# A change to a kernel

A Trainium2 kernel in Tile for eight cores. Each change is traced through the code before it is run; then its result is given, and at the end why.

## The inputs

From the reference program:

~~~python
D_MODEL = 1024
BATCH = 1
SEQ = 1024
DEPTH = 1
HEAD_DIM = D_MODEL // 16
ATTN_HEADS = 8
ATTN_KV_HEADS = 2
ATTN_GROUP = ATTN_HEADS // ATTN_KV_HEADS
ATTN_WIDTH = ATTN_HEADS * HEAD_DIM
KV_WIDTH = ATTN_KV_HEADS * HEAD_DIM
WINDOW = 128
BLOCK = 128
ROPE_THETA = 10000.0
POOL_WINDOWS = (2, 4, 8, 16)
POOL_GROUPS = 4
POOL_WIDTH = D_MODEL - ATTN_WIDTH
POOL_CH = POOL_WIDTH // POOL_GROUPS
MIX_WIDTH = ATTN_WIDTH + POOL_WIDTH
IN_WIDTH = ATTN_WIDTH + 2 * KV_WIDTH + POOL_WIDTH
PEER_HEADS = 8
PEER_N_KEYS = 128
PEER_N_EXPERTS = PEER_N_KEYS * PEER_N_KEYS
PEER_TOPK = 16
PEER_QDIM = 256
PEER_HALF = PEER_QDIM // 2
PEER_CHUNK = 128
DEEPNORM_ALPHA = (2.0 * DEPTH) ** 0.25
DEEPNORM_BETA = (8.0 * DEPTH) ** -0.25
LN_EPS = 1e-5
kernel_name = "hybrid_swa_sink_pool_peer_deepnorm_adaln"
_drawn_inputs = setup_float32
def setup_float32(seed: int = 0) -> dict:
    key = jax.random.key(0)
    ks = jax.random.split(key, 20)
    def nrm(k, shape, s):
        return jax.random.normal(k, shape, jnp.float32) * s
    col_scale = jnp.concatenate([
        jnp.ones((ATTN_WIDTH + KV_WIDTH,), jnp.float32),
        jnp.full((KV_WIDTH + POOL_WIDTH,), DEEPNORM_BETA, jnp.float32)])
    return {
        "x": nrm(ks[0], (BATCH, SEQ, D_MODEL), 1.0),
        "c": nrm(ks[1], (BATCH, D_MODEL), 1.0),
        "w_ada": nrm(ks[2], (DEPTH, D_MODEL, 6 * D_MODEL), 0.1 * D_MODEL ** -0.5),
        "b_ada": nrm(ks[3], (DEPTH, 6 * D_MODEL), 0.02),
        "w_in": nrm(ks[4], (DEPTH, D_MODEL, IN_WIDTH), D_MODEL ** -0.5) * col_scale,
        "attn_sinks": nrm(ks[5], (DEPTH, ATTN_HEADS), 1.0),
        "w_pool": nrm(ks[6], (DEPTH, POOL_GROUPS, POOL_CH, POOL_CH), POOL_CH ** -0.5),
        "pool_scale": 1.0 + nrm(ks[7], (DEPTH, POOL_WIDTH), 0.02),
        "w_out": nrm(ks[8], (DEPTH, MIX_WIDTH, D_MODEL), DEEPNORM_BETA * MIX_WIDTH ** -0.5),
        "ln1_g": 1.0 + nrm(ks[9], (DEPTH, D_MODEL), 0.02),
        "ln1_b": nrm(ks[10], (DEPTH, D_MODEL), 0.02),
        "w_pq": nrm(ks[11], (DEPTH, D_MODEL, PEER_HEADS * PEER_QDIM), D_MODEL ** -0.5),
        "peer_k1": nrm(ks[12], (DEPTH, PEER_N_KEYS, PEER_HALF), PEER_HALF ** -0.5),
        "peer_k2": nrm(ks[13], (DEPTH, PEER_N_KEYS, PEER_HALF), PEER_HALF ** -0.5),
        "peer_u": nrm(ks[14], (DEPTH, PEER_N_EXPERTS, D_MODEL), D_MODEL ** -0.5),
        "peer_v": nrm(ks[15], (DEPTH, PEER_N_EXPERTS, D_MODEL), DEEPNORM_BETA),
        "ln2_g": 1.0 + nrm(ks[16], (DEPTH, D_MODEL), 0.02),
        "ln2_b": nrm(ks[17], (DEPTH, D_MODEL), 0.02),
    }
def setup_float32(seed=0):
    import zlib
    import numpy as np
    out = dict(_drawn_inputs(seed))
    spreads = {}
    factors = {'attn_sinks': 8.0, 'pool_scale': 3.447, 'ln2_g': 2.86, 'ln2_b': 2.874}
    for name, (base, spread) in spreads.items():
        noise = np.random.default_rng([zlib.crc32(name.encode()), seed]).standard_normal(out[name].shape)
        drawn = base * np.exp(spread * noise) if base else spread * noise
        out[name] = __import__('jax').numpy.asarray(drawn.astype(out[name].dtype))
    for name, factor in factors.items():
        out[name] = (out[name] * factor).astype(out[name].dtype)
    return out
def setup_inputs():
    return {k: jnp.asarray(v).astype(jnp.bfloat16) for k, v in setup_float32(0).items()}
~~~

## The kernel

This version passes the check below. Lines that stand in the diff are not repeated here, as marked.

~~~python
import ml_dtypes
import numpy as np
import concourse.bass as bass
from concourse import mybir
BF = mybir.dt.bfloat16
HF = mybir.dt.float16
F32 = mybir.dt.float32
U16 = mybir.dt.uint16
ALU = mybir.AluOpType
ACTF = mybir.ActivationFunctionType
AX = mybir.AxisListType
GROUPS = [list(range(8))]
ALL = ("core_a", "core_b", "hbm")
ALPHA = 2.0 ** 0.25
EPS = 1e-5
NEG = -3.0e38
CAND = [(0, 1, 16), (1, 1, 8), (2, 2, 5), (4, 4, 3), (8, 8, 1)]
NCAND = sum(a * b for _, a, b in CAND)
def input_shard_spec():
    return {
        "w_ada": (None, None, ALL),
        "b_ada": (None, ALL),
        "peer_u": (None, ALL, None),
        "peer_v": (None, ALL, None),
    }
def _constants():
    ident = np.eye(128, dtype=np.float32)
    iota = np.broadcast_to(np.arange(128, dtype=np.float32), (128, 128))
    sel = np.zeros((2, 128, 32), np.float32)
    for i in range(2):
# ... lines 31 to 39 stand in the diff
        s = np.arange(256)[None, :]
        rel = q + 128 - s
        valid = (rel >= 0) & (rel < 128) & ((core > 0) | (s >= 128))
        cb[core, :, 0:256] = np.where(valid, 0.0, -1e30)
        for g, w in enumerate((2, 4, 8, 16)):
            for kb in range(2):
                src = np.arange(128)[:, None] + (kb - 1) * 128
                t = np.arange(128)[None, :]
                pos_t = t + core * 128
                cnt = np.minimum(pos_t + 1, w).astype(np.float32)
                inside = (src <= t) & (src > t - w) & (src + core * 128 >= 0)
                band = np.where(inside, 1.0 / cnt, 0.0) - (src == t)
                o = 256 + (g * 2 + kb) * 128
                cb[core, :, o : o + 128] = band
        cb[core, :, 1280:1408] = ident
# ... lines 55 to 60 stand in the diff
        cf[core, :, 0:256] = np.cos(ang)
        cf[core, :, 256:512] = np.sin(ang) * sign
        cf[core, :, 512:640] = ident
    return cb.astype(ml_dtypes.bfloat16), cf
def kernel(tc, ins, outs):
    nc = tc.nc
# ... lines 67 to 76 stand in the diff
        nc.allow_low_precision("bf16 operands with fp32 accumulation"),
        tc.sbuf_pool(name="big", bufs=1) as big,
        tc.sbuf_pool(name="keep", bufs=1) as keep,
        tc.psum_pool(name="ps", bufs=1) as ps,
    ):
        def at(off, shape, dt, name):
            return big.tile(shape, dt, name=name, offset=off)
        def pg():
            return ps.tile([128, 512], F32, name="pg", tag="pg", bufs=4)
        def ph():
            return ps.tile([128, 512], F32, name="ph", tag="ph", bufs=2)
# ... lines 88 to 94 stand in the diff
        o = VR
        cf = at(o, [128, 640], F32, "cf"); o += 2560
        xo = at(o, [128, 1024], BF, "xo"); o += 2048
        xp = at(o, [128, 1024], BF, "xp"); o += 2048
# ... lines 99 to 122 stand in the diff
        nc.sync.dma_start(out=vrows[16:20], in_=ins["pool_scale"][0].rearrange("(a b) -> a b", a=4))
        nc.sync.dma_start(out=sink_[:], in_=ins["attn_sinks"][0:1, :].to_broadcast((128, 8)))
        nc.sync.dma_start(out=w_pool[:], in_=ins["w_pool"][0].rearrange("g c e -> c g e"))
        nc.sync.dma_start(out=kk[:, 0], in_=ins["peer_k1"][0])
# ... lines 127 to 140 stand in the diff
        nc.gpsimd.tensor_copy(out=identh[:], in_=ident)
        one = keep.tile([1, 128], HF, name="one")
        nc.vector.memset(one[:], 1.0)
        mhalf = keep.tile([128, 1], F32, name="mhalf")
        nc.gpsimd.memset(mhalf[:], -0.5)
        nc.scalar.preload_act_table_set("natural_log_exp_and_others")
        pt = ptr()
        nc.tensor.transpose(pt[:, 0:8], c_rows[:], ident[0:8, 0:8])
        cT = keep.tile([128, 8], F32, name="cT")
        sc = keep.tile([128, 8], HF, name="sc")
        ec = keep.tile([128, 8], F32, name="ec")
        nc.vector.tensor_copy(out=cT[:], in_=pt[:, 0:8])
        nc.scalar.activation(ec[:], cT[:], ACTF.Exp, scale=-1.0)
        nc.vector.tensor_scalar(out=ec[:], in0=ec[:], scalar1=1.0, scalar2=None, op0=ALU.add)
        nc.vector.reciprocal(ec[:], ec[:])
        nc.vector.tensor_tensor(out=sc[:], in0=cT[:], in1=ec[:], op=ALU.mult)
        mod_mine = keep.tile([1, 768], HF, name="mod_mine")
        for n0, nn in ((0, 512), (512, 256)):
            pm = pg()
            for a in range(8):
                nc.tensor.matmul(pm[0:1, 0:nn], lhsT=sc[:, a : a + 1], rhs=w_ada[:, a, n0 : n0 + nn],
                                 start=(a == 0), stop=(a == 7))
            nc.vector.tensor_tensor(out=mod_mine[:, n0 : n0 + nn], in0=pm[0:1, 0:nn], in1=b_row[:, n0 : n0 + nn], op=ALU.add)
        with tc.collective(replica_groups=GROUPS, shared_outs=[mod_all[:]], sems=1, stream="mod") as cc:
            (recv,) = cc.sems
            inc = cc.remote_dma_broadcast_einops(mod_all[:], mod_mine[:], remote_sem=recv, repeat="R p f -> S p R f")
            cc.wait_inc(recv, inc, acquire=[mod_all[:]])
        mod_row = mod_all[:].rearrange("p r f -> p (r f)")
        xT_at = o
        xT = at(o, [128, 8, 256], HF, "xT"); o += 4096
        hT = at(o, [128, 8, 256], HF, "hT"); o += 4096
        for b, src in enumerate((xp, xo)):
            pt = ptr()
# ... lines 174 to 188 stand in the diff
        nc.vector.tensor_copy(out=vT[:], in_=pt[:, 0:20])
        kT = keep.tile([128, 2, 128], BF, name="kT")
        pt = ptr()
        for i in range(2):
            nc.tensor.transpose(pt[:, i * 128 : (i + 1) * 128], kk[:, i], ident)
        nc.vector.tensor_copy(out=kT[:], in_=pt[:, 0:256].rearrange("p (i k) -> p i k", i=2))
        nc.vector.tensor_copy(out=identf[:], in_=cf[:, 512:640])
        modT = keep.tile([128, 4, 8], F32, name="modT")
        pm = pg()
        for k, base in enumerate((0, 1024, 3072, 4096)):
            for a in range(8):
                nc.tensor.matmul(pm[:, k * 8 + a : k * 8 + a + 1], lhsT=mod_row[0:1, base + a * 128 : base + (a + 1) * 128],
                                 rhs=one[0:1, 0:1], start=True, stop=True)
        pmv = pm[:, 0:32].rearrange("p (k a) -> p k a", k=4)
        nc.vector.tensor_copy(out=modT[:, 0:4:2], in_=pmv[:, 0:4:2])
        nc.vector.tensor_scalar(out=modT[:, 1:4:2], in0=pmv[:, 1:4:2], scalar1=1.0, scalar2=None, op0=ALU.add)
        for a in range(8):
            if a % 2 == 0:
                nc.vector.tensor_scalar(out=hT[:, a], in0=xT[:, a], scalar1=modT[:, 1, a : a + 1], scalar2=modT[:, 0, a : a + 1],
                                        op0=ALU.mult, op1=ALU.add)
            else:
                nc.scalar.activation(hT[:, a], xT[:, a], ACTF.Identity, bias=modT[:, 0, a : a + 1], scale=modT[:, 1, a : a + 1])
        cosb, sinb = cf[:, 0:256], cf[:, 256:512]
        qT = at(o, [128, 4, 128], HF, "qT"); o += 1024
        kTt = at(o, [128, 2, 256], HF, "kTt"); o += 1024
        ra = at(o, [128, 512], HF, "ra"); o += 1024
# ... lines 215 to 234 stand in the diff
        nc.vector.tensor_tensor(out=v4(ra[:]), in0=v4(pq[:]), in1=bc(cosb[:, 128:256], 4), op=ALU.mult)
# ... lines 236 to 242 stand in the diff
                nc.tensor.matmul(pv[:, 0:128], lhsT=hT[:, a, b * 128 : (b + 1) * 128], rhs=w_in[:, a, 640:768], start=(a == 0), stop=(a == 7))
            for a in range(8):
# ... lines 245 to 251 stand in the diff
        assert o <= WR
        mx = keep.tile([128, 8], F32, name="mx")
        nm = keep.tile([128, 8], F32, name="nm")
# ... lines 255 to 288 stand in the diff
        nc.vector.tensor_copy(out=mixT[:, 0:4], in_=v4(po[:]))
        pd = keep.tile([128, 4, 128], HF, name="pd")
        pw = ph()
        for g in range(4):
            for b in range(2):
                nc.tensor.matmul(pw[:, g * 128 : (g + 1) * 128], lhsT=pp[:, b, g * 128 : (g + 1) * 128],
                                 rhs=cb[:, 256 + (g * 2 + b) * 128 : 256 + (g * 2 + b + 1) * 128], start=(b == 0), stop=(b == 1))
        nc.scalar.copy(out=pd[:], in_=v4(pw[:]))
        py = ph()
# ... lines 298 to 310 stand in the diff
        mv = keep.tile([128, 2], F32, name="mv")
        for n in range(2):
            pmx = pg()
            for m in range(8):
                nc.tensor.matmul(pmx[:], lhsT=mixT[:, m], rhs=w_out[:, m, n * 512 : (n + 1) * 512], start=(m == 0), stop=(m == 7))
            sl = slice(n * 512, (n + 1) * 512)
            nc.vector.tensor_tensor(out=zt[:, sl], in0=pmx[:], in1=g1b[:, sl], op=ALU.mult)
            nc.vector.scalar_tensor_tensor(out=z[:, sl], in0=xo[:, sl], scalar=ALPHA, in1=zt[:, sl], op0=ALU.mult, op1=ALU.add)
            nc.vector.bn_stats(out=st[:, n], in_=z[:, sl])
        nc.vector.bn_aggr(out=mv[:], in_=st[:].rearrange("p a b -> p (a b)"))
        nc.vector.tensor_scalar(out=mv[:, 1:2], in0=mv[:, 1:2], scalar1=EPS, scalar2=None, op0=ALU.add)
        nc.gpsimd.tensor_tensor(out=mv[:, 1:2], in0=mv[:, 1:2], in1=mhalf[:], op=ALU.pow)
        zn = keep.tile([128, 1024], HF, name="zn")
        A2 = keep.tile([128, 8], F32, name="A2")
        B2 = keep.tile([128, 8], F32, name="B2")
        nc.vector.tensor_tensor(out=A2[:], in0=vT[:, 0:8], in1=modT[:, 3], op=ALU.mult)
        nc.vector.tensor_tensor(out=B2[:], in0=vT[:, 8:16], in1=modT[:, 3], op=ALU.mult)
        nc.vector.tensor_tensor(out=B2[:], in0=B2[:], in1=modT[:, 2], op=ALU.add)
        h2 = keep.tile([128, 8, 128], HF, name="h2")
        h2all = at(HR, [128, 8, 8, 128], HF, "h2all")
# ... lines 331 to 337 stand in the diff
                if a % 2 == 0:
                    nc.vector.tensor_scalar(out=h2[:, aa], in0=pt[:, a * 128 : (a + 1) * 128], scalar1=A2[:, aa : aa + 1],
                                            scalar2=B2[:, aa : aa + 1], op0=ALU.mult, op1=ALU.add)
                else:
                    nc.scalar.activation(h2[:, aa], pt[:, a * 128 : (a + 1) * 128], ACTF.Identity, bias=B2[:, aa : aa + 1], scale=A2[:, aa : aa + 1])
        with tc.collective(replica_groups=GROUPS, shared_outs=[h2all[:]], sems=1, stream="h2") as cc:
            (recv,) = cc.sems
# ... lines 345 to 363 stand in the diff
        cmb = at(o, [128, 8, NCAND], F32, "cmb"); o += 8 * NCAND * 4
        cm2 = at(o, [128, 8, NCAND], F32, "cm2"); o += 8 * NCAND * 4
        c16 = at(o, [128, 8, 16], F32, "c16"); o += 512
        ex = at(o, [128, 8, 16], F32, "ex"); o += 512
        rows = at(o, [128, 3, 8, 16], F32, "rows"); o += 1536
        sm = at(o, [128, 4, 8], F32, "sm"); o += 128
        wk = [at(o + 512 * i, [128, 128], F32, "wk%d" % i) for i in range(4)]; o += 2048
        k1T, k2T = kT[:, 0], kT[:, 1]
        for grp in range(4):
            pq4 = pg()
            for i in range(4):
                m = grp * 4 + i
                for a in range(8):
                    nc.tensor.matmul(pq4[:, i * 128 : (i + 1) * 128], lhsT=w_pq[:, a, m * 128 : (m + 1) * 128], rhs=h2[:, a],
                                     start=(a == 0), stop=(a == 7))
            pv4 = pq4[:].rearrange("p (h s t) -> p s h t", h=2, s=2)
            nc.scalar.copy(out=q1T[:, grp * 2 : grp * 2 + 2], in_=pv4[:, 0])
            nc.scalar.copy(out=q2T[:, :, grp * 2 : grp * 2 + 2].rearrange("p t h -> p h t"), in_=pv4[:, 1])
        for hg in range(4):
            psc = pg()
            for i in range(2):
                h = hg * 2 + i
                nc.tensor.matmul(psc[:, (2 * i) * 128 : (2 * i + 1) * 128], lhsT=q1T[:, h], rhs=k1T, start=True, stop=True)
                nc.tensor.matmul(psc[:, (2 * i + 1) * 128 : (2 * i + 2) * 128], lhsT=q2T[:, :, h], rhs=k2T, start=True, stop=True)
            for i in range(2):
                h = hg * 2 + i
                for half, vx in ((0, v1), (1, v2)):
                    sc_ = psc[:, (2 * i + half) * 128 : (2 * i + half + 1) * 128]
                    w = wk[2 * (h % 2) + half]
                    nc.vector.max(out=vx[:, h, 0:8], in_=sc_)
                    nc.vector.match_replace(out=w[:], in_to_replace=vx[:, h, 0:8], in_values=sc_, imm_value=NEG)
                    nc.vector.max(out=vx[:, h, 8:16], in_=w[:])
                    if half == 0:
                        nc.vector.max_index(out=i1[:, h, 0:8], in_max=vx[:, h, 0:8], in_values=sc_)
                        nc.vector.max_index(out=i1[:, h, 8:16], in_max=vx[:, h, 8:16], in_values=w[:])
        off = 0
        for i0, ni, nj in CAND:
            nc.vector.tensor_tensor(out=cmb[:, :, off : off + ni * nj].rearrange("p h (i j) -> p h i j", j=nj),
                                    in0=v1[:, :, i0 : i0 + ni].unsqueeze(3).to_broadcast((128, 8, ni, nj)),
                                    in1=v2[:, :, 0:nj].unsqueeze(2).to_broadcast((128, 8, ni, nj)), op=ALU.add)
            off += ni * nj
        for h in range(8):
            nc.vector.max(out=c16[:, h, 0:8], in_=cmb[:, h])
            nc.vector.match_replace(out=cm2[:, h], in_to_replace=c16[:, h, 0:8], in_values=cmb[:, h], imm_value=NEG)
            nc.vector.max(out=c16[:, h, 8:16], in_=cm2[:, h])
        b16 = lambda t: t.unsqueeze(2).to_broadcast((128, 8, 16))
        nc.vector.tensor_tensor(out=ex[:], in0=c16[:], in1=b16(c16[:, :, 0]), op=ALU.subtract)
        nc.scalar.activation(ex[:], ex[:], ACTF.Exp)
        nc.vector.tensor_reduce(out=sm[:, 0], in_=ex[:], axis=AX.X, op=ALU.add)
        nc.scalar.activation(sm[:, 0], sm[:, 0], ACTF.Ln)
        nc.vector.tensor_tensor(out=sm[:, 0], in0=sm[:, 0], in1=c16[:, :, 0], op=ALU.add)
        ab = at(o, [128, 2, 8, 2], F32, "ab"); o += 128
        for i, vx in enumerate((v1, v2)):
            nc.vector.scalar_tensor_tensor(out=ab[:, i], in0=vx[:, :, 0:16:15], scalar=-1.0, in1=vx[:, :, 0:16:15], op0=ALU.mult, op1=ALU.max)
        nc.vector.tensor_tensor(out=ab[:, 0], in0=ab[:, 0], in1=ab[:, 1], op=ALU.add)
        nc.vector.tensor_tensor(out=sm[:, 1], in0=ab[:, 0, :, 0], in1=ab[:, 0, :, 1], op=ALU.add)
        nc.vector.scalar_tensor_tensor(out=sm[:, 1], in0=sm[:, 1], scalar=-(2.0 ** -21), in1=c16[:, :, 15], op0=ALU.mult, op1=ALU.add)
        nc.vector.tensor_copy(out=rows[:, 0], in_=i1[:])
        nc.vector.tensor_tensor(out=rows[:, 1], in0=v1[:], in1=b16(sm[:, 0]), op=ALU.subtract)
        nc.vector.tensor_tensor(out=rows[:, 2], in0=b16(sm[:, 1]), in1=v1[:], op=ALU.subtract)
        i1T = keep.tile([128, 128], HF, name="i1T")
        biasT = keep.tile([128, 128], F32, name="biasT")
        thrT = keep.tile([128, 128], F32, name="thrT")
        prt = ptr(F32)
        for i in range(3):
            nc.tensor.transpose(prt[:, i * 128 : (i + 1) * 128], rows[:, i].rearrange("p h i -> p (h i)"), identf[:])
# ... lines 430 to 477 stand in the diff
        for j in range(4):
            part = at(UT + 8 * KB + (j % 2) * 4 * KB, [128, 2, 1024], HF, "part%d" % j)
            got = at(UT + 16 * KB + (j % 3) * 4 * KB, [128, 2, 1024], HF, "got%d" % j)
            for i in range(2):
                t0 = (2 * j + i) * 16
# ... lines 483 to 489 stand in the diff
                        nc.tensor.matmul(pox[:], lhsT=act[:, k].rearrange("p r t -> p (r t)"), rhs=vw[:, k, n * 512 : (n + 1) * 512],
                                         start=(k == 0), stop=(k == 15))
                nc.vector.tensor_copy(out=part[:, i, 0:512], in_=po0[:])
                nc.scalar.copy(out=part[:, i, 512:1024], in_=po1[:])
            with tc.collective(replica_groups=GROUPS, shared_outs=[got[:]], sems=1, stream="y%d" % (j % 2)) as cc:
                (recv,) = cc.sems
# ... lines 496 to 503 stand in the diff
                sl = slice(n * 512, (n + 1) * 512)
                pred = ph()
                for i in range(2):
                    nc.tensor.matmul(pred[pr, :], lhsT=cb[:, 1536 + 32 * i : 1568 + 32 * i], rhs=got[:, i, sl], start=(i == 0), stop=(i == 1),
                                     tile_position=(0, 32 * j))
                nc.vector.tensor_tensor(out=zf[pr, sl], in0=pred[pr, :], in1=g2b[pr, sl], op=ALU.mult)
                nc.vector.scalar_tensor_tensor(out=zf[pr, sl], in0=x1[pr, sl], scalar=ALPHA, in1=zf[pr, sl], op0=ALU.mult, op1=ALU.add)
                nc.vector.bn_stats(out=st2[pr, n], in_=zf[pr, sl])
            nc.vector.bn_aggr(out=mv2[pr], in_=st2[pr].rearrange("p a b -> p (a b)"))
            nc.vector.tensor_scalar(out=mv2[pr, 1:2], in0=mv2[pr, 1:2], scalar1=EPS, scalar2=None, op0=ALU.add)
            nc.gpsimd.tensor_tensor(out=mv2[pr, 1:2], in0=mv2[pr, 1:2], in1=mhalf[pr], op=ALU.pow)
# ... lines 515 to 521 stand in the diff
                cc.wait_inc(recv, inc, acquire=[allx[pr]])
            nc.sync.dma_start(out=out[0].rearrange("(r p) d -> p r d", r=8)[pr], in_=allx[pr])
~~~

## The check

Each version is built for the chip and then run in the instruction-level simulator with its race detector on. The run must end, and the outputs must be finite and agree with the reference within bounds. A version can fail by a data race, a semaphore race, a deadlock, NaN or inf, wrong values, a read of memory that it has not written, or a refusal by the build. The simulator fills memory that was never written with NaN and refuses most reads of bytes that still belong to an earlier tile. Tile gives a tile its slot at its first write; tiles of one tag take their slots in the order in which the code first writes them, while other ready work may be reordered; a deadlock over slots is found when the kernel is built.

## Change 1, to the kernel above

~~~diff
--- before.py
+++ after.py
@@ -31,9 +31,16 @@
         for r in range(8):
             for t in range(16):
                 sel[i, r * 16 + t, i * 16 + t] = 1.0
-    cb = np.zeros((8, 128, 256 + 1024 + 128 + 128 + 64), np.float32)
+    cb = np.zeros((8, 128, 256 + 1024 + 128 + 128 + 64 + 640), np.float32)
     cf = np.zeros((8, 128, 256 + 256 + 128), np.float32)
     q = np.arange(128)[:, None]
+    rot = np.zeros((5, 128, 128), np.float32)
+    for p in range(128):
+        for v in range(2):
+            e = p % 64
+            rot[v, v * 64 + e, p] = 1.0
+            rot[2 + v, v * 64 + (e + 32) % 64, p] = 1.0
+        rot[4, (p // 64) * 64 + (p % 64 + 32) % 64, p] = 1.0
     half = 32
     freqs = (np.float32(10000.0) ** (-np.arange(half, dtype=np.float32) / np.float32(half))).astype(np.float32)
     for core in range(8):
@@ -55,6 +62,7 @@
         cb[core, :, 1408:1536] = iota
         cb[core, :, 1536:1568] = sel[0]
         cb[core, :, 1568:1600] = sel[1]
+        cb[core, :, 1600:2240] = rot.transpose(1, 0, 2).reshape(128, 640)
         pos = np.maximum(np.arange(256) + (core - 1) * 128, 0).astype(np.float32)
         ang = pos[None, :] * np.tile(freqs, 4)[:, None]
         sign = np.where((np.arange(128) % 64) < 32, -1.0, 1.0)[:, None]
@@ -67,10 +75,9 @@
     out = outs[0]
     cb_np, cf_np = _constants()
     cb_d = nc.inline_tensor(cb_np, name="const_bf")
+    ident_d = nc.inline_tensor(np.eye(128, dtype=np.float32).astype(ml_dtypes.bfloat16), name="const_id")
     cf_d = nc.inline_tensor(cf_np, name="const_f32")
     x, c = ins["x"], ins["c"]
-    pid = nc.sync.partition_id()
-    prev = (pid + 7) % 8
     KB = 1024
     with (
         nc.allow_non_contiguous_dma(reason="small vectors and strided weights"),
@@ -88,7 +95,9 @@
         def ptr(dt=BF):
             return ps.tile([128, 512 if dt == F32 else 1024], dt, name="ptr", tag="ptr", bufs=2)
         UT, VR, WR, XR, YR, HR = 0, 32 * KB, 64 * KB, 96 * KB, 128 * KB, 160 * KB
-        cb = keep.tile([128, 1600], BF, name="cb")
+        cb = keep.tile([128, 2240], BF, name="cb")
+        ident_t = keep.tile([128, 128], BF, name="ident_t")
+        ident_ = ident_t[:]
         c_rows = keep.tile([8, 128], BF, name="c_rows")
         vrows = keep.tile([20, 128], BF, name="vrows")
         sink_ = keep.tile([128, 8], BF, name="sink")
@@ -99,24 +108,24 @@
         w_ada = at(XR, [128, 8, 768], BF, "w_ada")
         w_in = at(XR + 12 * KB, [128, 8, 1280], BF, "w_in")
         w_out = at(XR + 32 * KB, [128, 8, 1024], BF, "w_out")
-        w_sw = at(XR + 48 * KB, [128, 8, 512], BF, "w_sw")
-        w_kd = at(XR + 56 * KB, [128, 8, 2, 2, 2, 64], BF, "w_kd")
         mod_all = at(HR, [1, 8, 768], HF, "mod_all")
         w_pool = at(HR + 12 * KB, [128, 4, 128], BF, "w_pool")
         b_row = at(HR + 13 * KB, [1, 768], BF, "b_row")
         kk = at(HR + 15 * KB, [128, 2, 128], BF, "kk")
-        w_pq = at(WR, [128, 8, 2048], BF, "w_pq")
-        nc.sync.dma_start(out=c_rows[:], in_=c[0].rearrange("(a b) -> a b", a=8))
-        nc.sync.dma_start(out=cb[:], in_=cb_d[bass.ds(pid, 1)].rearrange("o p n -> (o p) n"))
+        nc.scalar.dma_start(out=c_rows[:], in_=c[0].rearrange("(a b) -> a b", a=8))
         wa = ins["w_ada"][0].rearrange("(a p) n -> p a n", p=128)
         nc.sync.dma_start(out=w_ada[:, 0:4], in_=wa[:, 0:4])
         nc.sync.dma_start(out=w_ada[:, 4:8], in_=wa[:, 4:8])
-        nc.sync.dma_start(out=b_row[:], in_=ins["b_ada"][:, :])
+        nc.scalar.dma_start(out=b_row[:], in_=ins["b_ada"][:, :])
+        nc.scalar.dma_start(out=ident_, in_=ident_d[:, :])
+        pid = nc.sync.partition_id()
+        prev = (pid + 7) % 8
         nc.sync.dma_start(out=xo[:], in_=x[0, bass.ds(pid * 128, 128), :])
         nc.sync.dma_start(out=xp[:], in_=x[0, bass.ds(prev * 128, 128), :])
         wi = ins["w_in"][0].rearrange("(a p) n -> p a n", p=128)
         nc.sync.dma_start(out=w_in[:, 0:4], in_=wi[:, 0:4])
         nc.sync.dma_start(out=w_in[:, 4:8], in_=wi[:, 4:8])
+        nc.sync.dma_start(out=cb[:], in_=cb_d[bass.ds(pid, 1)].rearrange("o p n -> (o p) n"))
         nc.sync.dma_start(out=cf[:], in_=cf_d[bass.ds(pid, 1)].rearrange("o p n -> (o p) n"))
         nc.sync.dma_start(out=vrows[0:8], in_=ins["ln1_g"][0].rearrange("(a b) -> a b", a=8))
         nc.sync.dma_start(out=vrows[8:16], in_=ins["ln1_b"][0].rearrange("(a b) -> a b", a=8))
@@ -127,14 +136,18 @@
         nc.sync.dma_start(out=kk[:, 1], in_=ins["peer_k2"][0])
         wo = ins["w_out"][0]
         nc.sync.dma_start(out=w_out[:], in_=wo.rearrange("(a p) n -> p a n", p=128))
-        wq = ins["w_pq"][0].rearrange("(a p) n -> p a n", p=128)
+        un = at(WR, [128, 16, 1024], BF, "un")
+        usrc = ins["peer_u"][0].rearrange("(k p) n -> p k n", p=128)
         for i in range(4):
-            nc.sync.dma_start(out=w_pq[:, 2 * i : 2 * i + 2], in_=wq[:, 2 * i : 2 * i + 2])
+            nc.sync.dma_start(out=un[:, 4 * i : 4 * i + 4], in_=usrc[:, 4 * i : 4 * i + 4])
         sink_s = keep.tile([128, 8], F32, name="sink_s")
         sink = sink_s[:]
         nc.vector.tensor_copy(out=sink.rearrange("p (g k) -> p g k", g=2), in_=sink_[:].rearrange("p (k g) -> p g k", g=2))
+        nsink_s = keep.tile([128, 8], F32, name="nsink_s")
+        nsink = nsink_s[:]
+        nc.vector.tensor_scalar(out=nsink, in0=sink, scalar1=-1.0, scalar2=None, op0=ALU.mult)
         mask = cb[:, 0:256]
-        ident = cb[:, 1280:1408]
+        ident = ident_
         iota = cb[:, 1408:1536]
         identf = keep.tile([128, 128], F32, name="identf")
         identh = keep.tile([128, 128], HF, name="identh")
@@ -174,15 +187,6 @@
             for a in range(8):
                 nc.tensor.transpose(pt[:, a * 128 : (a + 1) * 128], src[:, a * 128 : (a + 1) * 128], ident)
             nc.vector.tensor_copy(out=xT[:, :, b * 128 : (b + 1) * 128], in_=pt[:].rearrange("p (a t) -> p a t", a=8))
-        wqk = w_in[:, :, 0:640].rearrange("p a (h s e) -> p a h s e", s=2, e=32)
-        wsv = w_sw[:].rearrange("p a (h s e) -> p a h s e", s=2, e=32)
-        wk_ = w_in[:, :, 512:640].rearrange("p a (v e) -> p a v e", v=2)
-        for u in range(2):
-            nc.vector.tensor_copy(out=w_kd[:, :, 0, :, u], in_=wk_)
-            for s in range(2):
-                nc.gpsimd.tensor_copy(out=w_kd[:, :, 1, :, u, 32 * s : 32 * s + 32], in_=wk_[:, :, :, 32 - 32 * s : 64 - 32 * s])
-        for s in range(2):
-            nc.vector.tensor_copy(out=wsv[:, :, :, s], in_=wqk[:, :, 0:8, 1 - s])
         vT = keep.tile([128, 20], F32, name="vT")
         pt = ptr()
         nc.tensor.transpose(pt[:, 0:20], vrows[:], ident[0:20, 0:20])
@@ -215,20 +219,28 @@
         rb = at(o, [128, 512], HF, "rb"); o += 1024
         rc = at(o, [128, 512], HF, "rc"); o += 1024
         rd = at(o, [128, 512], HF, "rd"); o += 1024
-        pk, pks, pq, pqs = pg(), pg(), pg(), pg()
-        for w, pkx in ((0, pk), (1, pks)):
-            for v in range(2):
-                for a in range(8):
-                    nc.tensor.matmul(pkx[:, v * 256 : (v + 1) * 256], lhsT=w_kd[:, a, w, v].rearrange("p u e -> p (u e)"), rhs=hT[:, a],
-                                     start=(a == 0), stop=(a == 7))
-        for w, pqx in ((w_in, pq), (w_sw, pqs)):
-            for j in range(4):
-                for a in range(8):
-                    nc.tensor.matmul(pqx[:, j * 128 : (j + 1) * 128], lhsT=w[:, a, j * 128 : (j + 1) * 128], rhs=hT[:, a, 128:256],
-                                     start=(a == 0), stop=(a == 7))
         v4 = lambda t: t.rearrange("p (j t) -> p j t", j=4)
         v2_ = lambda t: t.rearrange("p (j t) -> p j t", j=2)
         bc = lambda t, n: t.unsqueeze(1).to_broadcast((128, n, t.shape[-1]))
+        rot = cb[:, 1600:2240].rearrange("p (i n) -> p i n", i=5)
+        kn = at(o, [128, 256], HF, "kn"); o += 512
+        qn = at(o, [128, 512], HF, "qn"); o += 1024
+        pkn = ph()
+        for a in range(8):
+            nc.tensor.matmul(pkn[:, 0:256], lhsT=w_in[:, a, 512:640], rhs=hT[:, a], start=(a == 0), stop=(a == 7))
+        nc.scalar.copy(out=kn[:], in_=pkn[:, 0:256])
+        pq = pg()
+        for j in range(4):
+            for a in range(8):
+                nc.tensor.matmul(pq[:, j * 128 : (j + 1) * 128], lhsT=w_in[:, a, j * 128 : (j + 1) * 128], rhs=hT[:, a, 128:256],
+                                 start=(a == 0), stop=(a == 7))
+        nc.scalar.copy(out=qn[:], in_=pq[:])
+        pk, pks, pqs = pg(), pg(), pg()
+        for v in range(2):
+            nc.tensor.matmul(pk[:, v * 256 : (v + 1) * 256], lhsT=rot[:, v], rhs=kn[:], start=True, stop=True)
+        for v in range(2):
+            nc.tensor.matmul(pks[:, v * 256 : (v + 1) * 256], lhsT=rot[:, 2 + v], rhs=kn[:], start=True, stop=True)
+        nc.tensor.matmul(pqs[:], lhsT=rot[:, 4], rhs=qn[:], start=True, stop=True)
         nc.vector.tensor_tensor(out=v2_(rc[:]), in0=v2_(pk[:]), in1=bc(cosb, 2), op=ALU.mult)
         nc.vector.tensor_tensor(out=v2_(rd[:]), in0=v2_(pks[:]), in1=bc(sinb, 2), op=ALU.mult)
         nc.vector.tensor_tensor(out=kTt[:], in0=v2_(rc[:]), in1=v2_(rd[:]), op=ALU.add)
@@ -236,7 +248,7 @@
         nc.vector.tensor_tensor(out=v4(rb[:]), in0=v4(pqs[:]), in1=bc(sinb[:, 128:256], 4), op=ALU.mult)
         nc.vector.tensor_tensor(out=qT[:], in0=v4(ra[:]), in1=v4(rb[:]), op=ALU.add)
         vv = at(o, [128, 2, 128], HF, "vv"); o += 512
-        pp = at(xT_at, [128, 2, 512], HF, "pp")
+        pp = at(o, [128, 2, 512], HF, "pp"); o += 2048
         for b in range(2):
             pv, pl = ph(), ph()
             for a in range(8):
@@ -245,7 +257,18 @@
                 nc.tensor.matmul(pl[:], lhsT=hT[:, a, b * 128 : (b + 1) * 128], rhs=w_in[:, a, 768:1280], start=(a == 0), stop=(a == 7))
             nc.scalar.copy(out=vv[:, b], in_=pv[:, 0:128])
             nc.scalar.copy(out=pp[:, b], in_=pl[:])
-        P = at(o, [128, 8, 256], HF, "P"); o += 4096
+        g1b = at(YR + 16 * KB, [128, 1024], F32, "g1b")
+        g2b = keep.tile([128, 1024], HF, name="g2b")
+        for dst, base in ((g1b, 2048), (g2b, 5120)):
+            for n in range(2):
+                pgt = ptr(F32)
+                nc.tensor.matmul(pgt[:], lhsT=one[0:1, :], rhs=mod_row[0:1, base + n * 512 : base + (n + 1) * 512], start=True, stop=True)
+                nc.scalar.activation(dst[:, n * 512 : (n + 1) * 512], pgt[:], ACTF.Identity, bias=1.0)
+        w_pq = at(XR, [128, 8, 2048], BF, "w_pq")
+        wq = ins["w_pq"][0].rearrange("(a p) n -> p a n", p=128)
+        for i in range(4):
+            nc.sync.dma_start(out=w_pq[:, 2 * i : 2 * i + 2], in_=wq[:, 2 * i : 2 * i + 2])
+        P = at(xT_at, [128, 8, 256], HF, "P")
         PT = at(o, [128, 4, 512], HF, "PT"); o += 4096
         diag = at(o, [128, 8, 128], HF, "diag"); o += 2048
         mixT = keep.tile([128, 8, 128], HF, name="mixT")
@@ -255,34 +278,37 @@
         rs = keep.tile([128, 8], F32, name="rs")
         es = keep.tile([128, 8], F32, name="es")
         S = []
+        po = ph()
         for b in range(4):
             sp = pg()
+            g, kv = b // 2, b % 2
+            hs = slice(2 * b, 2 * b + 2)
             for i in range(2):
-                g, kv = b // 2, b % 2
                 nc.tensor.matmul(sp[:, i * 256 : (i + 1) * 256], lhsT=ident, rhs=mask, start=True, stop=False, skip_group_check=True)
                 nc.tensor.matmul(sp[:, i * 256 : (i + 1) * 256], lhsT=qT[g * 64 : (g + 1) * 64, 2 * kv + i], rhs=kTt[g * 64 : (g + 1) * 64, kv],
                                  start=False, stop=True, skip_group_check=True)
-            nc.vector.tensor_reduce(out=mx[:, 2 * b : 2 * b + 2], in_=sp[:].rearrange("p (i k) -> p i k", i=2), axis=AX.X, op=ALU.max)
+            nc.vector.tensor_reduce(out=mx[:, hs], in_=sp[:].rearrange("p (i k) -> p i k", i=2), axis=AX.X, op=ALU.max)
+            nc.vector.scalar_tensor_tensor(out=nm[:, hs], in0=mx[:, hs], scalar=-0.125, in1=nsink[:, hs], op0=ALU.mult, op1=ALU.min)
             S.append(sp)
-        nc.vector.scalar_tensor_tensor(out=mx[:], in0=mx[:], scalar=0.125, in1=sink, op0=ALU.mult, op1=ALU.max)
-        nc.vector.tensor_scalar(out=nm[:], in0=mx[:], scalar1=-1.0, scalar2=None, op0=ALU.mult)
-        nc.vector.tensor_tensor(out=es[:], in0=sink, in1=mx[:], op=ALU.subtract)
-        nc.scalar.activation(es[:], es[:], ACTF.Exp)
-        for h in range(8):
-            nc.scalar.activation(P[:, h], S[h // 2][:, (h % 2) * 256 : (h % 2 + 1) * 256], ACTF.Exp,
-                                 bias=nm[:, h : h + 1], scale=0.125, accum_out=rs[:, h : h + 1])
-        nc.vector.tensor_tensor(out=rs[:], in0=rs[:], in1=es[:], op=ALU.add)
-        nc.vector.reciprocal(rs[:], rs[:])
-        nc.vector.tensor_tensor(out=diag[:], in0=bc(ident, 8), in1=rs[:].unsqueeze(2).to_broadcast((128, 8, 128)), op=ALU.mult)
-        po = ph()
+            for i in range(2):
+                h = 2 * b + i
+                nc.scalar.activation(P[:, h], sp[:, i * 256 : (i + 1) * 256], ACTF.Exp,
+                                     bias=nm[:, h : h + 1], scale=0.125, accum_out=rs[:, h : h + 1])
         for b in range(4):
             g, kv = b // 2, b % 2
+            hs = slice(2 * b, 2 * b + 2)
+            nc.gpsimd.tensor_tensor(out=es[:, hs], in0=sink[:, hs], in1=nm[:, hs], op=ALU.add)
+            nc.scalar.activation(es[:, hs], es[:, hs], ACTF.Exp)
+            nc.vector.tensor_tensor(out=rs[:, hs], in0=rs[:, hs], in1=es[:, hs], op=ALU.add)
+            nc.vector.reciprocal(rs[:, hs], rs[:, hs])
+            (nc.gpsimd if b == 0 else nc.vector).tensor_tensor(
+                out=diag[:, hs], in0=bc(ident, 2), in1=rs[:, hs].unsqueeze(2).to_broadcast((128, 2, 128)), op=ALU.mult)
             pt4 = pg()
             for i in range(2):
                 for kb in range(2):
                     nc.tensor.matmul(pt4[:, (kb * 2 + i) * 128 : (kb * 2 + i + 1) * 128], lhsT=P[:, 2 * b + i, kb * 128 : (kb + 1) * 128],
                                      rhs=diag[:, 2 * b + i], start=True, stop=True)
-            (nc.scalar.copy if b % 2 else nc.vector.tensor_copy)(out=PT[:, b], in_=pt4[:])
+            (nc.vector.tensor_copy if b % 2 else nc.scalar.copy)(out=PT[:, b], in_=pt4[:])
             for kb in range(2):
                 nc.tensor.matmul(po[g * 64 : (g + 1) * 64, kv * 256 : (kv + 1) * 256], lhsT=vv[:, kb, kv * 64 : (kv + 1) * 64],
                                  rhs=PT[:, b, kb * 256 : (kb + 1) * 256], start=(kb == 0), stop=(kb == 1))
@@ -298,13 +324,6 @@
         for g in range(4):
             nc.tensor.matmul(py[:, g * 128 : (g + 1) * 128], lhsT=w_pool[:, g], rhs=pd[:, g], start=True, stop=True)
         nc.vector.tensor_tensor(out=mixT[:, 4:8], in0=v4(py[:]), in1=vT[:, 16:20].unsqueeze(2).to_broadcast((128, 4, 128)), op=ALU.mult)
-        g1b = at(XR, [128, 1024], F32, "g1b")
-        g2b = keep.tile([128, 1024], F32, name="g2b")
-        for dst, base in ((g1b, 2048), (g2b, 5120)):
-            for n in range(2):
-                pgt = ph()
-                nc.tensor.matmul(pgt[:], lhsT=one[0:1, :], rhs=mod_row[0:1, base + n * 512 : base + (n + 1) * 512], start=True, stop=True)
-                nc.vector.tensor_scalar(out=dst[:, n * 512 : (n + 1) * 512], in0=pgt[:], scalar1=1.0, scalar2=None, op0=ALU.add)
         z = at(XR + 4 * KB, [128, 1024], F32, "z")
         zt = at(XR + 8 * KB, [128, 1024], F32, "zt")
         st = keep.tile([128, 2, 6], F32, name="st")
@@ -331,7 +350,7 @@
         for n in range(2):
             sl = slice(n * 512, (n + 1) * 512)
             nc.vector.tensor_scalar(out=zn[:, sl], in0=z[:, sl], scalar1=mv[:, 0:1], scalar2=mv[:, 1:2], op0=ALU.subtract, op1=ALU.mult)
-            pt = ptr(HF)
+            pt = ps.tile([128, 1024], HF, name="ph", tag="ph", bufs=2)
             for a in range(4):
                 aa = n * 4 + a
                 nc.tensor.transpose(pt[:, a * 128 : (a + 1) * 128], zn[:, aa * 128 : (aa + 1) * 128], identh[:])
@@ -345,19 +364,15 @@
             inc = cc.remote_dma_broadcast_einops(h2all[:].rearrange("p r a t -> p r (a t)"), h2[:].rearrange("p a t -> p (a t)"),
                                                  remote_sem=recv, repeat="R p f -> S p R f")
             cc.wait_inc(recv, inc, acquire=[h2all[:]])
-        uT = at(UT, [128, 16, 8, 128], BF, "uT")
+        uT = [at(UT + 16 * KB * i, [128, 8, 8, 128], BF, "uT%d" % i) for i in range(2)]
         for k in range(16):
-            ur = keep.tile([128, 1024], BF, name="ur", tag="ur", bufs=2)
-            nc.sync.dma_start(out=ur[:], in_=ins["peer_u"][0, k * 128 : (k + 1) * 128, :])
             pt = ptr()
             for a in range(8):
-                nc.tensor.transpose(pt[:, a * 128 : (a + 1) * 128], ur[:, a * 128 : (a + 1) * 128], ident)
-            (nc.vector.tensor_copy if k % 2 else nc.scalar.copy)(out=uT[:, k], in_=pt[:].rearrange("p (a e) -> p a e", a=8))
-        vw = at(VR, [128, 16, 1024], BF, "vw")
-        vsrc = ins["peer_v"][0].rearrange("(k p) n -> p k n", p=128)
+                nc.tensor.transpose(pt[:, a * 128 : (a + 1) * 128], un[:, k, a * 128 : (a + 1) * 128], ident)
+            (nc.vector.tensor_copy if k % 2 else nc.scalar.copy)(out=uT[k // 8][:, k % 8], in_=pt[:].rearrange("p (a e) -> p a e", a=8))
         o = YR
         q1T = at(o, [128, 8, 128], HF, "q1T"); o += 2048
-        q2T = at(o, [128, 128, 8], HF, "q2T"); o += 2048
+        q2T = keep.tile([128, 128, 8], HF, name="q2T")
         v1 = at(o, [128, 8, 16], F32, "v1"); o += 512
         v2 = at(o, [128, 8, 16], F32, "v2"); o += 512
         i1 = at(o, [128, 8, 16], U16, "i1"); o += 256
@@ -430,48 +445,73 @@
         nc.vector.tensor_copy(out=i1T[:], in_=prt[:, 0:128])
         nc.vector.tensor_copy(out=biasT[:], in_=prt[:, 128:256])
         nc.vector.tensor_copy(out=thrT[:], in_=prt[:, 256:384])
-        gs = at(WR, [128, 8, 16, 128], HF, "gs")
-        for q in range(32):
+        fence = at(VR, [128, 8], HF, "fence")
+        nc.gpsimd.tensor_copy(out=fence[:], in_=h2all[:, 7, 7, 0:8])
+        vw = at(VR, [128, 16, 1024], BF, "vw")
+        vsrc = ins["peer_v"][0].rearrange("(k p) n -> p k n", p=128)
+        for i in range(4):
+            nc.sync.dma_start(out=vw[:, 4 * i : 4 * i + 4], in_=vsrc[:, 4 * i : 4 * i + 4])
+        hid = at(XR, [128, 16, 1024], HF, "hid")
+        gs = [at(WR + 8 * KB * j, [128, 8, 16, 32], HF, "gs%d" % j) for j in range(4)]
+        gr = [at(YR + 8 * KB * j, [128, 8, 16, 32], HF, "gr%d" % j) for j in range(4)]
+        todo = [(k, n, a) for k in range(16) for n in range(2) for a in range(8)]
+        cur = {}
+        def stage1(m, evac):
+            for k, n, a in todo[:m]:
+                if a == 0:
+                    cur["p"] = ph()
+                nc.tensor.matmul(cur["p"][:], lhsT=uT[k // 8][:, k % 8, a], rhs=h2all[:, n * 4 : n * 4 + 4, a], start=(a == 0), stop=(a == 7))
+                if a == 7:
+                    e = evac[(2 * k + n) % len(evac)]
+                    (nc.scalar.copy if e == "A" else nc.vector.tensor_copy)(out=hid[:, k, n * 512 : (n + 1) * 512], in_=cur["p"][:])
+            del todo[:m]
+        psas, Es, As, Bs = {}, {}, {}, {}
+        def replicate(q):
             t0 = q * 4
-            psa = pg()
+            psa = psas[q] = pg()
             qr = keep.tile([128, 4, 8, 16], HF, name="qr", tag="qr", bufs=2)
             nc.gpsimd.tensor_copy(out=qr[:], in_=q2T[:, t0 : t0 + 4].unsqueeze(3).to_broadcast((128, 4, 8, 16)))
             for i in range(4):
                 nc.tensor.matmul(psa[:, i * 128 : (i + 1) * 128],
                                  lhsT=qr[:, i].rearrange("p h j -> p (h j)"), rhs=k2T, start=True, stop=True)
             E = keep.tile([128, 4, 128], HF, name="E", tag="E", bufs=2)
-            B = keep.tile([128, 4, 128], HF, name="B", tag="B", bufs=2)
-            A = keep.tile([128, 4, 128], HF, name="A", tag="A", bufs=2)
+            B = Bs[q] = keep.tile([128, 4, 128], HF, name="B", tag="B", bufs=3)
+            A = As[q] = keep.tile([128, 4, 128], HF, name="A", tag="A", bufs=3)
             tcol = lambda t: t[:, t0 : t0 + 4].unsqueeze(2).to_broadcast((128, 4, 128))
-            nc.vector.tensor_tensor(out=A[:], in0=bc(iota, 4), in1=tcol(i1T), op=ALU.is_equal)
             for i in range(4):
                 nc.scalar.activation(E[:, i], psa[:, i * 128 : (i + 1) * 128], ACTF.Exp, bias=biasT[:, t0 + i : t0 + i + 1])
             nc.vector.tensor_tensor(out=B[:], in0=v4(psa[:]), in1=tcol(thrT), op=ALU.is_ge)
             (nc.gpsimd if q % 2 else nc.vector).tensor_tensor(out=B[:], in0=B[:], in1=E[:], op=ALU.mult)
+            nc.vector.tensor_tensor(out=A[:], in0=bc(iota, 4), in1=tcol(i1T), op=ALU.is_equal)
+        def gate(q):
+            t0 = (q % 8) * 4
             psg = pg()
             for i in range(4):
-                nc.tensor.matmul(psg[:, i * 128 : (i + 1) * 128], lhsT=B[:, i], rhs=A[:, i], start=True, stop=True)
-            nc.scalar.copy(
-                out=gs[:, :, :, t0 : t0 + 4].rearrange("p c k t -> p t (c k)"), in_=v4(psg[:]))
-        gr = at(YR, [128, 8, 16, 128], HF, "gr")
-        with tc.collective(replica_groups=GROUPS, shared_outs=[gr[:]], sems=1, stream="gate") as cc:
-            (recv,) = cc.sems
-            inc = cc.remote_dma_broadcast_einops(gr[:].rearrange("p r k t -> p r (k t)"), gs[:].rearrange("p s k t -> p s (k t)"),
-                                                 remote_sem=recv, rearrange="R p S f -> S p R f")
-            cc.wait_inc(recv, inc, acquire=[gr[:]])
-        hid = at(XR, [128, 16, 1024], HF, "hid")
-        for k in range(16):
-            for n in range(2):
-                phd = ph()
-                for a in range(8):
-                    nc.tensor.matmul(phd[:], lhsT=uT[:, k, a], rhs=h2all[:, n * 4 : n * 4 + 4, a], start=(a == 0), stop=(a == 7))
-                (nc.scalar.copy if (k * 2 + n) % 3 == 0 else nc.vector.tensor_copy)(out=hid[:, k, n * 512 : (n + 1) * 512], in_=phd[:])
-        for i in range(4):
-            nc.sync.dma_start(out=vw[:, 4 * i : 4 * i + 4], in_=vsrc[:, 4 * i : 4 * i + 4])
-        lg = at(WR + 24 * KB, [128, 4, 1024], BF, "lg")
+                nc.tensor.matmul(psg[:, i * 128 : (i + 1) * 128], lhsT=Bs[q][:, i], rhs=As[q][:, i], start=True, stop=True)
+            nc.scalar.copy(out=gs[q // 8][:, :, :, t0 : t0 + 4].rearrange("p c k t -> p t (c k)"), in_=v4(psg[:]))
+        def exchange(j):
+            with tc.collective(replica_groups=GROUPS, shared_outs=[gr[j][:]], sems=1, stream="gate%d" % (j % 2)) as cc:
+                (recv,) = cc.sems
+                inc = cc.remote_dma_broadcast_einops(gr[j][:].rearrange("p r k t -> p r (k t)"), gs[j][:].rearrange("p s k t -> p s (k t)"),
+                                                     remote_sem=recv, rearrange="R p S f -> S p R f")
+                cc.wait_inc(recv, inc, acquire=[gr[j][:]])
+        with tc.manual_schedule(engines={mybir.EngineType.PE}):
+            stage1(80, "A")
+            replicate(0)
+            replicate(1)
+            for q in range(32):
+                stage1(2, "AD")
+                if q + 2 < 32:
+                    replicate(q + 2)
+                stage1(3 + q % 2 if q < 31 else 8, "AD")
+                gate(q)
+                if q % 8 == 7:
+                    exchange(q // 8)
+            stage1(len(todo), "AD")
+        lg = at(HR, [128, 4, 1024], BF, "lg")
         for i, nm_ in enumerate(("ln1_g", "ln1_b", "ln2_g", "ln2_b")):
             nc.sync.dma_start(out=lg[:, i], in_=ins[nm_][0:1, :].to_broadcast((128, 1024)))
-        x1 = at(UT + 28 * KB, [128, 1024], F32, "x1")
+        x1 = at(HR + 8 * KB, [128, 1024], F32, "x1")
         nc.gpsimd.tensor_tensor(out=x1[:], in0=zn[:], in1=lg[:, 0], op=ALU.mult)
         nc.gpsimd.tensor_tensor(out=x1[:], in0=x1[:], in1=lg[:, 1], op=ALU.add)
         hv = hid[:].rearrange("p k (r t) -> p k r t", r=8)
@@ -483,7 +523,7 @@
                 act = at(UT + i * 4 * KB, [128, 16, 8, 16], HF, "act%d%d" % (j, i))
                 nc.scalar.activation(act[:], hv[:, :, :, t0 : t0 + 16], ACTF.Gelu)
                 nc.vector.tensor_tensor(out=act[:].rearrange("p k r t -> p r k t"), in0=act[:].rearrange("p k r t -> p r k t"),
-                                        in1=gr[:, :, :, t0 : t0 + 16], op=ALU.mult)
+                                        in1=gr[j][:, :, :, i * 16 : i * 16 + 16], op=ALU.mult)
                 po0, po1 = pg(), pg()
                 for k in range(16):
                     for n, pox in enumerate((po0, po1)):
@@ -496,8 +536,8 @@
                 inc = cc.remote_dma_broadcast_einops(got[:], part[:], remote_sem=recv, rearrange="R (S t) i n -> S (R t) i n", sizes={"t": 16})
                 cc.wait_inc(recv, inc, acquire=[got[:]])
             pr = slice(32 * j, 32 * j + 32)
-            zf = at(WR, [128, 1024], F32, "zf%d" % j) if j == 0 else zf
-            xf = at(WR + 4 * KB, [128, 1024], BF, "xf%d" % j) if j == 0 else xf
+            zf = at(UT + 28 * KB, [128, 1024], F32, "zf%d" % j) if j == 0 else zf
+            xf = at(HR + 12 * KB, [128, 1024], BF, "xf%d" % j) if j == 0 else xf
             st2 = keep.tile([128, 2, 6], F32, name="st2", tag="st2", bufs=2)
             mv2 = keep.tile([128, 2], F32, name="mv2", tag="mv2", bufs=2)
             for n in range(2):
@@ -515,7 +555,7 @@
             nc.vector.tensor_scalar(out=zf[pr], in0=zf[pr], scalar1=mv2[pr, 0:1], scalar2=mv2[pr, 1:2], op0=ALU.subtract, op1=ALU.mult)
             nc.vector.tensor_tensor(out=zf[pr], in0=zf[pr], in1=lg[pr, 2], op=ALU.mult)
             nc.vector.tensor_tensor(out=xf[pr], in0=zf[pr], in1=lg[pr, 3], op=ALU.add)
-            allx = at(WR + 8 * KB, [128, 8, 1024], BF, "allx") if j == 0 else allx
+            allx = at(WR, [128, 8, 1024], BF, "allx") if j == 0 else allx
             with tc.collective(replica_groups=GROUPS, shared_outs=[allx[pr]], sems=1, stream="o%d" % (j % 2)) as cc:
                 (recv,) = cc.sems
                 inc = cc.remote_dma_broadcast_einops(allx[pr], xf[pr], remote_sem=recv, repeat="R p f -> S p R f")
~~~

### Trace

1. Hunks in order.
- Constants: `cb` grows to 2240 columns; columns 1600:2240 hold `rot`.
- Head: `ident_d` is added; `pid`/`prev` move below the `w_ada` loads.
- Tiles: `ident_t` is new; `w_sw`, `w_kd` and the old `w_pq` at WR go.
- Loads: `un` at WR now takes `peer_u`; `nsink` is new.
- The weight-swizzle copies go; `kn`, `qn` and five `rot` matmuls replace them (tags ph, pg).
- `pp` moves from `xT_at` to `o`, `P` from `o` to `xT_at`; `g1b` goes to YR+16 KB; `g2b` becomes HF; `w_pq` goes to XR.
- Attention softmax is done per pair of heads; `po` (ph) is taken earlier.
- The old `g1b`/`g2b` block goes; the `z` and `zt` lines are unchanged context.
- The `zn` transpose uses tag ph; `uT` becomes two tiles; `q2T` moves to keep.
- Gating is split into `replicate`, `gate`, `exchange` and `stage1`, with four `gs`/`gr` tiles.
- `lg`, `x1`, `zf`, `xf` and `allx` move.

2. Is `rot` right? `rot[v, v*64+e, p] = 1` as lhsT gives out[p] = kn[v*64 + p%64], which is key head v duplicated. `rot[2+v]` takes (e+32)%64, the swapped half. `rot[4]` swaps halves inside each 64 rows, for queries. These match the removed `w_kd` and `w_sw`. The column counts, 5*128 = 640 and 1600+640 = 2240, agree.

3. Who writes `ident_` before `nc.tensor.transpose(pt[:, 0:8], c_rows[:], ident[0:8, 0:8])`? `nc.scalar.dma_start(out=ident_, in_=ident_d[:, :])` does, and it is traced earlier, so the tile dependency covers it. `prev` is first used by the `xp` load, after its new definition.

4. PSUM tags. `pq, pk, pks, pqs` are four pg tiles; `pkn` is ph. In attention, `sp` takes four pg and `pt4` reuses the slot of sp 0 after its two Exps, which do not depend on `pt4`. `po` holds one ph from before the scores until its copy into `mixT`; `pw` and `py` are later. The HF `ph` tile is 1024*2 = 2048 bytes, one bank. No cycle appears here.

5. Softmax: `nm = min(-0.125*mx, -sink)` is -max(0.125*mx, sink), and `es = sink + nm` is sink - max. Both agree with the removed lines. The GpSimd operands (`sink`, `nm`, `es`, `ident`, `rs`, `diag`) are all SBUF.

6. VR sum in bytes: cf 2560, xo 2048, xp 2048, xT 4096, hT 4096, qT to rd 6*1024, kn 512, qn 1024, vv 512, pp 2048, PT 4096, diag 2048. The total is 31232, under 32768, so WR is not reached. `P` is 4096 bytes over `xT`, whose last readers are the `hT` lines.

7. Now the moved `w_pq`. `w_pq = at(XR, [128, 8, 2048], BF, "w_pq")` is 8*2048*2 = 32768 bytes: XR to XR+32 KB. Underneath lie `w_ada` (12 KB) and `w_in` (20 KB), last read by the `mod_mine` matmuls and by the `pv`/`pl` matmuls. Those come before it in the code and need nothing of `w_pq`, so this takeover closes.

8. What else lies in XR..XR+32 KB before `w_pq` is finally read? The unchanged lines say `z = at(XR + 4 * KB, [128, 1024], F32, "z")` and `zt = at(XR + 8 * KB, ...)`. Each is 4096 bytes: z covers XR+4..8 KB, zt XR+8..12 KB. Row a of `w_pq` is 4096 bytes, so z is exactly a = 1 and zt exactly a = 2. Before the change, `w_pq` was at WR and only `g1b` sat at XR, so no such overlap existed.

9. Are the lifetimes disjoint? `w_pq` is first written by the four DMAs placed right after the `g1b`/`g2b` loop. `zt` is first written at `nc.vector.tensor_tensor(out=zt[:, sl], in0=pmx[:], ...)`, and `z` on the next line, both later in code. `w_pq` is read only after that, in the `pq4` loop: `lhsT=w_pq[:, a, m * 128 : (m + 1) * 128], rhs=h2[:, a]`, with a = 1 and a = 2 among the trips from grp 0 to grp 3. So `w_pq` is live across the first writes of `zt` and `z`.

10. What happens at that write? A tile's release depends on all its accessors, and a later tile over the same bytes gets its place at its first write. So the first write of `zt` waits for the release of `w_pq`, hence for the last `pq4` matmul (grp 3, m = 15, a = 7). That matmul reads `h2`, which comes from transposes of `zn`, which comes from `z`, which is computed from `zt`. The cycle is: zt write → w_pq release → pq4 matmul → h2 → zn → z → zt write. No semaphore order breaks it.

11. Could the `w_pq` loads fall after `z` instead? Their DMAs need only `w_ada` and `w_in` finished, and they stand earlier in the code; nothing printed delays them until after `zn`. If overlapping offsets were instead simply overwritten, the `pq4` matmuls would read bytes owned by `z` and `zt`, and the simulator refuses such a read. Either way the version does not survive.

12. Remaining places, briefly. `stage1` pops 256 triples: 80 first, then small portions with `cur["p"]` carried across; the final call takes any rest. A and B have three buffers for q, q+1 and q+2. pg holds at most three live tiles there. `gr` is 4*8 KB in YR, after the query tiles end. `zf` at UT+28 KB and `got` at UT+16..28 KB do not overlap. `fence` holds VR until it has read `h2all`, and `vw` follows it. Keep changes: +1280 (cb), +256 (ident_t), +32 (nsink), +2048 (q2T), +2048 (A, B), -2048 (g2b), -4096 (ur), a net decrease.

13. Weighing: the one fault found is certain by addresses, `w_pq` against `z`/`zt` at XR+4..12 KB. Since Tile makes a new owner wait for the old one's release, a slot cycle found at build is expected first. The refused read of another tile's bytes is the second candidate, and wrong values a distant third. The forecast is deadlock.

Verdict before the run: it deadlocks (chance of passing: 3 in 100).

### Result

The version deadlocked.

~~~text
concourse.bass_interp.DeadlockException: Deadlock detected!
Tile zt_511 (needed by I-523, InstTensorTensor from kernel.py::336) is waiting for a slot of tag 'offset=106496 bytes=4096 bufs=1 align_bytes=32' of pool 'big' (bufs=1); live tiles on the bytes of that tag's free slots: w_pq_390.
Tile got0_2130 (needed by I-2210, InstRemoteDMABroadcastHostgenTriggerAnt from kernel.py::534) is waiting for a slot of tag 'offset=16384 bytes=4096 bufs=1 align_bytes=32' of pool 'big' (bufs=1); live tiles on the bytes of that tag's free slots: uT1_575.
Tile got1_2244 (needed by I-2324, InstRemoteDMABroadcastHostgenTriggerAnt from kernel.py::534) is waiting for a slot of tag 'offset=20480 bytes=4096 bufs=1 align_bytes=32' of pool 'big' (bufs=1); live tiles on the bytes of that tag's free slots: uT1_575.
Tile lg_2121 (needed by I-2122, InstDMACopy from kernel.py::513) is waiting for a slot of tag 'offset=163840 bytes=8192 bufs=1 align_bytes=32' of pool 'big' (bufs=1); live tiles on the bytes of that tag's free slots: h2all_548.
If tiles on the same bytes must be live at the same time, give one of them other bytes, for example with offset= or a larger ring window.
Core 0, ins I-524, InstTensorScalarPtr from kernel.py::337 deadlocked waiting for instruction I-523, InstTensorTensor from kernel.py::336 to complete in instruction I-524
Core 0, ins I-525, InstBNStats from kernel.py::338 deadlocked waiting for instruction I-524, InstTensorScalarPtr from kernel.py::337 to complete in instruction I-525
Core 0, ins I-536, InstTensorScalarPtr from kernel.py::337 deadlocked waiting for instruction I-535, InstTensorTensor from kernel.py::336 to complete in instruction I-536
Core 0, ins I-537, InstBNStats from kernel.py::338 deadlocked waiting for instruction I-536, InstTensorScalarPtr from kernel.py::337 to complete in instruction I-537
[cut]
~~~

## Trying a fix

Steps 8 to 10 found this fault: `zt_511` waits at offset 106496, which is XR+8 KB, for `w_pq_390`. `z` at XR+4 KB has the same flaw. Both need bytes free throughout `w_pq`'s life; YR+20..28 KB lies beyond `w_out` and `g1b`. The message is cut.

~~~diff
--- before.py
+++ after.py
@@ -325,6 +325,6 @@
             nc.tensor.matmul(py[:, g * 128 : (g + 1) * 128], lhsT=w_pool[:, g], rhs=pd[:, g], start=True, stop=True)
         nc.vector.tensor_tensor(out=mixT[:, 4:8], in0=v4(py[:]), in1=vT[:, 16:20].unsqueeze(2).to_broadcast((128, 4, 128)), op=ALU.mult)
-        z = at(XR + 4 * KB, [128, 1024], F32, "z")
-        zt = at(XR + 8 * KB, [128, 1024], F32, "zt")
+        z = at(YR + 20 * KB, [128, 1024], F32, "z")
+        zt = at(YR + 24 * KB, [128, 1024], F32, "zt")
         st = keep.tile([128, 2, 6], F32, name="st")
         mv = keep.tile([128, 2], F32, name="mv")
~~~

`w_out` ends at YR+16 KB and `g1b` at YR+20 KB, so `z` and `zt` wait for nothing live. The query tiles end below YR+12 KB, and `gr[2]` and `gr[3]` take the bytes only after `zn` is made. The `got` and `lg` waits should go once `stage1` can run. The main risk is a hidden fault in the gate exchange or the manual PE order, but the counts leave passing likely. Chance of passing: 84 in 100.

The patched version passed the check.

The run confirms that moving the two tiles removes the cycle, and with it the `got0`, `got1` and `lg` waits; the patched version was not run on a chip. The patch cures the fault for the check and keeps every part of the change. "throughout `w_pq`'s life" is false: `z` and `zt` need their bytes only until `zn` is made, before the `pq4` matmuls. UT would also do, with `uT` then waiting for `zn`.

## Why change 1 failed

The rule that decides the case is Tile's: of tiles placed by offset that overlap, the first writes keep program order, each waiting for the last use of the tiles written earlier on its bytes. An old owner whose last use needs the new owner's data can never be released. Before the change `w_pq` stood at WR, and the tile under `z` and `zt` was `w_ada`, last read by the `mod_mine` matmuls, which need neither.

On a chip. The build stops while the instructions are being ordered, so no program exists and nothing reaches a chip.

The trace in hindsight. The forecast before change 1 was right, by the right cause: steps 8 to 10 decided it.

False in step 4: "`po` holds one ph from before the scores". The `po = ph()` call takes no slot; its first write is the matmul after `PT`, in the second loop.

False in step 8: "only `g1b` sat at XR". `w_ada` (XR to XR + 12 KB) and `w_in` stood there too, though their last readers need nothing of `z` or `zt`.

Step 11's other branch, a refused read, is settled: the build met the cycle first.

Step 12's "at most three live tiles" is not what the code bounds: `psa` of q+1 and q+2 and `psg` of q-1 and q are four consecutive pg tiles that may all still be unread once `gate(q)` has written, and the tag's four slots hold them. The patched version passed with the other places of step 12 as they stand; no run tested them one by one.

To carry over. When a tile moves to other fixed bytes, list every tile that overlaps those bytes, unchanged lines included, in the order of their first writes in the code, and check that no use of an earlier one needs the data of a later one.
